# A change to a kernel

A Trainium2 kernel in Tile. Each change is traced through the code before it is run; then its result is given, and at the end why.

## The inputs

From the reference program:

~~~python
D_MODEL = 2048
BATCH = 1
SEQ = 256
DEPTH = 1
GRID_W = 64
CTX_LEN = 256
N_MOD = 6
SSD_HEAD_DIM = 64
SSD_HEADS = 32
SSD_WIDTH = SSD_HEADS * SSD_HEAD_DIM
SSD_GROUPS = 4
SSD_HPG = SSD_HEADS // SSD_GROUPS
SSD_STATE = 128
SSD_BC = SSD_GROUPS * SSD_STATE
SSD_CHUNK = 128
CONV_W = 4
CONV_PAD_LEFT = 2
LRU_WIDTH = D_MODEL
LRU_HEADS = 16
LRU_HEAD_DIM = LRU_WIDTH // LRU_HEADS
LRU_C = 8.0
FFN_HIDDEN = ((8 * D_MODEL + 2) // 3 + 255) // 256 * 256
IN_SIZES = (SSD_WIDTH, SSD_WIDTH, SSD_BC, SSD_BC, 2 * SSD_HEADS, LRU_WIDTH, LRU_WIDTH)
IN_COLS = sum(IN_SIZES)
IN_SPLITS = tuple(int(s) for s in np.cumsum(IN_SIZES)[:-1])
EPS = 1e-6
kernel_name = "hybrid_ssd_rglru_prefix_dit_block"
_first_inputs = setup_inputs
_narrow_inputs = setup_inputs
~~~

The reference program's inputs, by name, type and shape:

~~~text
x: float32 [1, 256, 2048]
c: float32 [1, 2048]
ctx: float32 [1, 256, 2048]
c_ctx: float32 [2048]
w_ada: float32 [1, 2048, 12288]
b_ada: float32 [1, 12288]
norm_mix: float32 [1, 2048]
norm_ffn: float32 [1, 2048]
w_in: float32 [1, 2048, 9280]
ssd_conv_w: float32 [1, 4, 3072]
ssd_conv_b: float32 [1, 3072]
ssd_dt_bias: float32 [1, 2, 32]
ssd_a_log: float32 [1, 2, 32]
ssd_d: float32 [1, 32]
ssd_norm: float32 [1, 2048]
w_out_ssd: float32 [1, 2048, 2048]
lru_conv_w: float32 [1, 4, 2048]
lru_conv_b: float32 [1, 2048]
lru_w_a: float32 [1, 2, 16, 128, 128]
lru_b_a: float32 [1, 2, 2048]
lru_w_x: float32 [1, 2, 16, 128, 128]
lru_b_x: float32 [1, 2, 2048]
lru_lambda: float32 [1, 2, 2048]
w_out_lru: float32 [1, 2048, 2048]
w_gate: float32 [1, 2048, 4096]
b_gate: float32 [1, 4096]
w_o: float32 [1, 2048, 2048]
ffn_w13: float32 [1, 2048, 11264]
ffn_w2: float32 [1, 5632, 2048]
final_norm: float32 [2048]
~~~

## The kernel

This version passes the check below. Parts that the changes do not touch are left out, as marked.

~~~python
# ... lines 1 to 3 stand in the diff
from concourse import mybir
from concourse._compat import with_exitstack
F32 = mybir.dt.float32
F32R = mybir.dt.float32r
AF = mybir.ActivationFunctionType
ALU = mybir.AluOpType
PSUM = bass.MemoryType.PSUM
P = 128
D = 2048
KT = D // P
T = 256
NH = 32
NG = 4
GRID_W = 64
ROWS = T // GRID_W
FH = 5632
FT = FH // P
# ... lines 21 to 26 stand in the diff
    ("lba", 32), ("lbx", 32), ("lam", 32), ("bgate", 32), ("c", 16), ("cc", 16),
]
COL = {}
_n = 0
for _k, _w in _COLS:
    COL[_k] = _n
# ... lines 33 to 46 stand in the diff
    cp = ctx.enter_context(tc.tile_pool(name="cp", bufs=1))
    wp = ctx.enter_context(tc.tile_pool(name="wp", bufs=4))
    tp = ctx.enter_context(tc.tile_pool(name="tp", bufs=2))
    big = ctx.enter_context(tc.tile_pool(name="big", bufs=1))
    pp = ctx.enter_context(tc.tile_pool(name="pp", bufs=2, space=PSUM))
    V = cp.tile([P, NCOL], F32, name="V")
    nc.sync.dma_start(V, vec)
    K = cp.tile([P, 3 * P + 2], F32, name="K")
    nc.sync.dma_start(K, cst)
    ident, mU, mL, sel = K[:, 0:P], K[:, P:2 * P], K[:, 2 * P:3 * P], K[:, 3 * P:3 * P + 2]
    DV = cp.tile([64, 2], F32, name="DV")
# ... lines 58 to 63 stand in the diff
    def col(name, i=0, n=1):
        o = COL[name] + i
        return V[:, o:o + n]
    T1 = big.tile([P, KT, 2 * T], F32R, name="T1")
    T2 = big.tile([P, KT, 2 * T], F32R, name="T2")
    yD = tc.dram_tile([KT, P, T], F32, name="yD")
# ... lines 70 to 75 stand in the diff
        return ps_tile("mm", name, 3)
    def lru_ps(name):
        return ps_tile("lru", name, 2)
    def ssd_ps(name):
        return ps_tile("ssd", name, 3)
# ... lines 81 to 87 stand in the diff
        dve.tensor_tensor(b, a, a, ALU.mult)
        dve.tensor_scalar(c, b, 1.0 / 17, None, ALU.mult)
        for k in (15, 13, 11, 9, 7, 5, 3):
            dve.scalar_tensor_tensor(c, c, 1.0 / k, b, ALU.add, ALU.mult)
        dve.scalar_tensor_tensor(a, c, 1.0, a, ALU.add, ALU.mult)
        dve.tensor_scalar(b, x, 0.0, None, ALU.max)
        dve.scalar_tensor_tensor(dst, a, 2.0, b, ALU.mult, ALU.add)
    def prep(job):
        job.w = []
        for k0 in range(0, job.kts, KP):
            n = min(KP, job.kts - k0)
            raw = wp.tile([P, KP, P], F32, tag="raw", name="raw", bufs=4)
            nc.sync.dma_start(raw[:, :n, :job.m], job.src[:, k0:k0 + n, :])
            if job.m < P:
                dve.memset(raw[:, :n, job.m:], 0.0)
            h = wp.tile([P, KP, P], F32R, tag="wh", name="wh", bufs=4)
            l = wp.tile([P, KP, P], F32R, tag="wl", name="wl", bufs=4)
# ... lines 105 to 110 stand in the diff
        for k in range(job.kts):
            h, l = job.w[k // KP]
            wh, wl = h[:, k % KP, :], l[:, k % KP, :]
            s, e = k == 0, k == last
            if job.mode == "both":
                pe.matmul(ps, wh, T1[:, k, :], start=s, stop=False)
                pe.matmul(ps, wh, T2[:, k, :], start=False, stop=False)
                pe.matmul(ps, wl, T1[:, k, :], start=False, stop=e)
            elif job.mode == "lat":
                pe.matmul(ps[:, :T], wh, T1[:, k, :T], start=s, stop=False)
                pe.matmul(ps[:, :T], wh, T2[:, k, :T], start=False, stop=False)
                pe.matmul(ps[:, :T], wl, T1[:, k, :T], start=False, stop=e)
            else:
# ... lines 124 to 139 stand in the diff
        dve.tensor_tensor(t, ps[:, :T], t, ALU.add)
        return t
    def split(dst, src):
        act.copy(dst[:, :T], src)
# ... lines 144 to 206 stand in the diff
            act.copy(pad[:, 1, 2:2 + T], ps[:, T:])
        else:
            act.copy(pad[:, :nseq, 2:2 + T], ps[:, :nseq * T].rearrange("p (s t) -> p s t", s=nseq))
# ... lines 210 to 281 stand in the diff
        wt = sd["wt"] = dk.tile([P, 7, 64], F32, name="wt")
        dec = sd["dec"] = dk.tile([P, 64], F32, name="dec")
        with tc.tile_pool(name="dp", bufs=1) as dp:
            x, t0, t1, t2, dt = (dp.tile([64, 2 * T], F32, name=f"dt{i}") for i in range(5))
# ... lines 286 to 292 stand in the diff
            on = ones[:64]
            o2 = t0
            dve.memset(o2, 1.0)
            ac = dp.tile([64, T], F32, name="ac")
            ex = dp.tile([64, P + T], F32, name="ex")
            f, b = slice(0, 32), slice(32, 64)
# ... lines 299 to 304 left out
            dve.memset(ex, 0.0)
            scan(ex[f, 0:P - 1][:, ::-1], da[f, 1:P][:, ::-1], P - 1, f)
            scan(ex[b, 1:P], da[b, P:2 * P - 1], P - 1, b)
            scan(ex[f, P:P + T - 1][:, ::-1], da[f, T + 1:2 * T][:, ::-1], T - 1, f)
            scan(ex[b, P + 1:P + T], da[b, T:2 * T - 1], T - 1, b)
# ... lines 310 to 316 stand in the diff
            pt = ssd_ps("pt")
            for i, src in enumerate((dt[:, 0:P], dt[:, P:T], ac[:, 0:P], ac[:, P:T],
                                     ex[:, 0:P], ex[:, P:2 * P], ex[:, 2 * P:])):
                pe.transpose(pt[:, 64 * i:64 * i + 64], src, ident[:64, :64])
            act.copy(wt.rearrange("p a b -> p (a b)"), pt[:, :7 * 64])
            dg = dp.tile([64, 64], F32, name="dg")
            dve.tensor_scalar(dg[f], ident[f, :64], ac[f, P - 1:P], None, ALU.mult)
# ... lines 324 to 335 stand in the diff
        def f(ps):
            gp = sd["gp"]
            Cm = sd["C"] = gp.tile([P, T], F32, tag="C", name="Cm", bufs=2)
            conv(ps, Cm.unsqueeze(1), col("cw", 4 * (20 + g), 4), col("cb", 20 + g), 1)
            sd["XS"] = gp.tile([P, 4, 2 * T], F32, tag="XS", name="XS", bufs=2)
        return f
    def xs_evac(g, t):
        def f(ps):
# ... lines 344 to 429 stand in the diff
                    for e in range(2):
# ... lines 431 to 485 stand in the diff
            act.activation(acc, t, AF.Square)
        else:
            act.activation(q, t, AF.Square)
            dve.tensor_tensor(acc, acc, q, ALU.add)
    def total_rstd(acc, name):
# ... lines 491 to 549 stand in the diff
            t = halves(ps, "wo")
# ... lines 551 to 574 stand in the diff
    def ffn_jobs(n):
# ... lines 576 to 606 stand in the diff
        return np.asarray(inputs[n])
    def ktiles(w):
        k, n = w.shape
        return w.reshape(k // P, P, n // P, P).transpose(2, 1, 0, 3)
# ... lines 611 to 614 left out
    z, xs, bc, dt, xr, yr = np.split(w_in, [2048, 4096, 5120, 5184, 7232], axis=1)
    w_ada = a("w_ada")[0]
    sh, sc = w_ada[:, :D], w_ada[:, D:2 * D]
    def ada(w):
# ... lines 619 to 634 left out
    x = a("x")[0].T.reshape(KT, P, T)
    cx = a("ctx")[0].T.reshape(KT, P, T)
    wa, wx = a("lru_w_a")[0], a("lru_w_x")[0]
    return [
        np.concatenate([x, cx], axis=2).transpose(1, 0, 2),
# ... lines 640 to 646 stand in the diff
        ktiles(a("ffn_w13")[0]), ktiles(a("ffn_w2")[0]),
    ]
def kernel(**inputs):
    import numpy as _np
    import concourse.bacc as _bacc
    import concourse.tile as _tile
# ... lines 653 to 656 left out
    for i, a in enumerate(_layout(inputs)):
        a = _np.ascontiguousarray(a)
        arrays[f"in_{i}_dram"] = a
        args.append(nc.dram_tensor(f"in_{i}_dram", a.shape, _mybir.dt.from_np(a.dtype), kind="ExternalInput").ap())
    args.append(nc.dram_tensor("out_0_dram", (P, KT, T), F32, kind="ExternalOutput").ap())
# ... lines 662 to 666 left out
~~~

## The check

Each version is built for the chip and then run in the instruction-level simulator with its race detector on. The run must end, and the outputs must be finite and agree with the reference within bounds. A version can fail by a data race, a semaphore race, a deadlock, NaN or inf, wrong values, a read of memory that it has not written, or a refusal by the build. The simulator fills memory that was never written with NaN and refuses most reads of bytes that still belong to an earlier tile. Tile gives a tile its slot at its first write; tiles of one tag take their slots in the order in which the code first writes them, while other ready work may be reordered; a deadlock over slots is found when the kernel is built. The race detector takes semaphore waits and drains, with what follows from them, as order. Queue order serves between TensorE's matmuls and transposes, except in the row-tile case below; on another engine it does not order a compute instruction's write after an earlier compute instruction's read, whatever the distance. It also counts as data races, when nothing orders them, two engines on one PSUM bank and 32-partition quadrant, reads included; two matmuls from different row tiles of one tiling mode into one bank and quadrant; and two Pool instructions in which different Q7 cores both read or both write the same 16 partitions, the cores being counted from each operand's start partition. A wait on an engine's compute instruction covers its earlier compute instructions. Most reads of SBUF or PSUM bytes last written under another tensor's name are refused, padding included.

## Change 1, to the kernel above

~~~diff
--- before.py
+++ after.py
@@ -1,3 +1,4 @@
+from collections import deque
 from contextlib import ExitStack
 import concourse.bass as bass
 import concourse.tile as tile
@@ -21,6 +22,7 @@
 EPS = 1e-6
 LRU_C = 8.0
 KP = 8
+N0 = 7
 _COLS = [
     ("nmix", 16), ("nffn", 16), ("fnorm", 16), ("ssdn", 16), ("bada", 96),
     ("cw", 96), ("cb", 24), ("dsk", 16), ("lcw", 64), ("lcb", 16),
@@ -33,14 +35,15 @@
     _n += _w
 NCOL = _n
 class Job:
-    def __init__(self, src, kts, mode, act, evac, m=P):
+    def __init__(self, src, kts, mode, act, evac, m=P, pre=None):
         self.src, self.kts, self.mode, self.act, self.evac, self.m = src, kts, mode, act, evac, m
+        self.pre = pre
         self.w = None
 @with_exitstack
 def hybrid_block(
     ctx: ExitStack, tc: tile.TileContext,
     xT, crow, vec, dtv, cst, w_ada_m, w_ada_r,
-    w_xr, w_xs, w_bc, w_dt, w_yr, w_z, w_gate, lru_w, w_os, w_ol, w_o, w13, w2, out,
+    w_x0, w_xr, w_xs, w_bc, w_dt, w_yr, w_z, w_gate, lru_w, w_os, w_ol, w_o, w13, w2, out,
 ):
     nc = tc.nc
     act, dve, pe = nc.scalar, nc.vector, nc.tensor
@@ -58,6 +61,7 @@
     nc.sync.dma_start(DV, dtv)
     ones = cp.tile([P, P], F32, name="ones")
     dve.memset(ones, 1.0)
+    junk = cp.tile([P, 1], F32, name="junk")
     epsb = cp.tile([P, 2], F32, name="epsb")
     dve.memset(epsb[:, 0:1], EPS)
     dve.memset(epsb[:, 1:2], 1e-30)
@@ -70,6 +74,13 @@
     rD = tc.dram_tile([KT, P, T], F32, name="rD")
     gD = tc.dram_tile([2 * KT, P, T], F32, name="gD")
     acD = tc.dram_tile([2, 2, NH, P], F32, name="acD")
+    prev = [None]
+    def fn(dst, src, func, **kw):
+        i = act.activation(dst, src, func, **kw).ins
+        if prev[0] is not None:
+            tc.add_manual_dep(i, prev[0].name, mybir.DependencyInfo(
+                mybir.DependencyClass.NoSync, mybir.DependencyReason.DATA), reason="table order")
+        prev[0] = i
     def ps_tile(tag, name, bufs):
         return pp.tile([P, 2 * T], F32, tag=tag, name=name, bufs=bufs)
     def mm_ps(name):
@@ -81,7 +92,7 @@
     def log1p_exp(dst, x, tmp):
         a, b, c = tmp
         dve.scalar_tensor_tensor(a, x, -1.0, x, ALU.mult, ALU.min)
-        act.activation(a, a, AF.Exp)
+        fn(a, a, AF.Exp)
         dve.tensor_scalar(b, a, 2.0, None, ALU.add)
         dve.reciprocal(c, b)
         dve.tensor_tensor(a, a, c, ALU.mult)
@@ -105,6 +116,8 @@
             act.copy(h[:, :n], raw[:, :n])
             dve.tensor_sub(l[:, :n], raw[:, :n], h[:, :n].bitcast(F32))
             job.w.append((h, l))
+        if job.pre:
+            job.pre()
     def product(job):
         ps = mm_ps("ps")
         last = job.kts - 1
@@ -124,16 +137,29 @@
                 a = job.act(k)
                 pe.matmul(ps, wh, a, start=s, stop=False, skip_group_check=True)
                 pe.matmul(ps[:, T:], wl, a[:, :T], start=False, stop=e, skip_group_check=True)
+        dbg[:] = job.w
         job.w = None
         job.evac(ps)
-    def run(jobs, ahead=2):
-        for j in jobs[:ahead]:
-            if j.w is None:
-                prep(j)
+    bg = deque()
+    dbg = []
+    def run(jobs, ahead=2, after=(), ada=(), every=1):
+        line = list(jobs) + list(after)
+        ada = deque(ada)
         for i, j in enumerate(jobs):
-            if i + ahead < len(jobs) and jobs[i + ahead].w is None:
-                prep(jobs[i + ahead])
+            for a in line[i:i + ahead + 1]:
+                if a.w is None:
+                    prep(a)
             product(j)
+            if i % every == every - 1 and ada:
+                ada_rest(ada.popleft())
+            for _ in range(2 if len(bg) > 7 else 1):
+                if bg:
+                    bg.popleft()()
+        for n in ada:
+            ada_rest(n)
+    def flush():
+        while bg:
+            bg.popleft()()
     def halves(ps, name):
         t = tp.tile([P, T], F32, tag="hv", name=name, bufs=4)
         act.copy(t, ps[:, T:])
@@ -144,63 +170,99 @@
         dve.tensor_sub(dst[:, T:], src, dst[:, :T].bitcast(F32))
     def rstd_of(ps, n, name):
         r = tp.tile([P, n], F32, tag="rstd", name=name, bufs=1)
-        act.activation(r, ps[:, :n], AF.Sqrt, bias=epsb[:, 0:1], scale=1.0 / D)
+        fn(r, ps[:, :n], AF.Sqrt, bias=epsb[:, 0:1], scale=1.0 / D)
         dve.reciprocal(r, r)
         return r
     MA = cp.tile([P, 4, KT], F32, name="MA")
-    SL = cp.tile([P, 32], F32, name="SL")
+    SL = cp.tile([P, 3, 32], F32, name="SL")
     with tc.tile_pool(name="st", bufs=1) as sp:
         X = sp.tile([P, KT, 2 * T], F32, name="X")
         for q in range(4):
             nc.sync.dma_start(X[:, 4 * q:4 * q + 4, :], xT[:, 4 * q:4 * q + 4, :])
         C = sp.tile([P, KT, 32], F32, name="C")
         dve.memset(C, 0.0)
-        act.activation(C[:, :, 0], col("c", 0, KT), AF.Silu)
-        act.activation(C[:, :, 1], col("cc", 0, KT), AF.Silu)
+        fn(C[:, :, 0], col("c", 0, KT), AF.Silu)
+        fn(C[:, :, 1], col("cc", 0, KT), AF.Silu)
         lt = [sp.tile([P, 32], F32, name=f"lt{i}") for i in range(4)]
         dve.tensor_scalar(lt[3], col("lam", 0, 32), -1.0, None, ALU.mult)
-        log1p_exp(SL, lt[3], lt[:3])
-        dve.tensor_scalar(SL, SL, -LRU_C, None, ALU.mult)
-        ssq = lru_ps("ssq")
-        for k in range(KT):
+        log1p_exp(lt[3], lt[3], lt[:3])
+        for i, m in enumerate((-LRU_C, -2 * LRU_C, LRU_C)):
+            dve.tensor_scalar(SL[:, i, :], lt[3], m, None, ALU.mult)
+        acc = sp.tile([P, 2 * T], F32, name="acc")
+        act.activation(acc, X[:, 0, :], AF.Square)
+        for k in range(1, KT):
             sq = sp.tile([P, 2 * T], F32, tag="sq", name="sq", bufs=2)
             act.activation(sq, X[:, k, :], AF.Square)
-            pe.matmul(ssq, ones, sq, start=k == 0, stop=k == KT - 1)
+            dve.tensor_tensor(acc, acc, sq, ALU.add)
+        ssq = lru_ps("ssq")
+        pe.matmul(ssq, ones, acc, start=True, stop=True)
         r1 = rstd_of(ssq, 2 * T, "r1")
-        for k in range(KT):
-            dve.tensor_tensor(X[:, k, :], X[:, k, :], r1, ALU.mult)
-        for j in range(KT):
-            pa = ssd_ps("pa")
+        ras = {}
+        def ada_mix(j):
+            pa = lru_ps("pa")
             for q in range(4):
-                w = sp.tile([P, 4, 2 * P], F32, tag="wa", name="wa", bufs=5)
+                w = sp.tile([P, 4, 2 * P], F32, tag="wa", name="wa", bufs=7)
                 nc.sync.dma_start(w, w_ada_m[j, :, 4 * q:4 * q + 4, :])
                 for g in range(4):
                     pe.matmul(pa[32 * g:32 * g + 32, :2 * P], C[:, 4 * q + g, :], w[:, g, :],
                               start=q == 0, stop=q == 3, tile_position=(0, 32 * g))
-            ra = sp.tile([P, 2 * P], F32, tag="ra", name="ra", bufs=2)
+            ra = ras[j] = sp.tile([P, 2 * P], F32, tag="ra", name="ra", bufs=3)
             act.copy(ra, pa[:, :2 * P])
+        def modulated(j):
+            dve.tensor_tensor(X[:, j, :], X[:, j, :], r1, ALU.mult)
+            ra = ras.pop(j)
             pb = lru_ps("pb")
-            pe.matmul(pb[:, 0:2], ra[:, :P], sel, start=True, stop=True)
-            pe.matmul(pb[:, 2:4], ra[:, P:], sel, start=True, stop=True)
-            dve.tensor_scalar(MA[:, 2:4, j], pb[:, 2:4], col("bada", j), None, ALU.add)
-            dve.tensor_scalar(MA[:, 0:2, j], pb[:, 0:2], col("bada", KT + j), 1.0, ALU.add, ALU.add)
-            dve.tensor_scalar(MA[:, 0:2, j], MA[:, 0:2, j], col("nmix", j), None, ALU.mult)
-            tt = sp.tile([P, 2 * T], F32, tag="tt", name="tt", bufs=2)
+            pe.transpose(pb[:, :P], ra[:, :P], ident)
+            pe.transpose(pb[:, P:2 * P], ra[:, P:], ident)
+            m = sp.tile([P, 2, 2], F32, tag="m", name="m", bufs=2)
+            dve.tensor_reduce(m, pb[:, :2 * P].rearrange("p (s g w) -> p s w g", s=2, g=4)[:, :, 0:2, :],
+                              mybir.AxisListType.X, ALU.add)
+            dve.tensor_scalar(MA[:, 2:4, j], m[:, 1, :], col("bada", j), None, ALU.add)
+            dve.tensor_scalar(m[:, 0, :], m[:, 0, :], col("bada", KT + j), 1.0, ALU.add, ALU.add)
+            dve.tensor_scalar(MA[:, 0:2, j], m[:, 0, :], col("nmix", j), None, ALU.mult)
+            tt = sp.tile([P, 2 * T], F32, tag="sq", name="tt", bufs=2)
             for s in range(2):
                 sl = slice(s * T, s * T + T)
                 sc, sh = MA[:, s, j:j + 1], MA[:, 2 + s, j:j + 1]
                 act.activation(T1[:, j, sl], X[:, j, sl], AF.Identity, bias=sh, scale=sc)
                 dve.tensor_scalar(tt[:, sl], X[:, j, sl], sc, sh, ALU.mult, ALU.add)
             dve.tensor_sub(T2[:, j, :], tt, T1[:, j, :].bitcast(F32))
+        ps0 = [mm_ps("ps0") for _ in range(3)] + [lru_ps("ps0")] + [ssd_ps("ps0") for _ in range(3)]
+        def slice_prep(k):
+            raw = wp.tile([P, KP, P], F32, tag="raw", name="raw0", bufs=4)
+            nc.sync.dma_start(raw[:, :N0], w_x0[k])
+            h = wp.tile([P, KP, P], F32R, tag="wh", name="wh0", bufs=4)
+            l = wp.tile([P, KP, P], F32R, tag="wl", name="wl0", bufs=4)
+            act.copy(h[:, :N0], raw[:, :N0])
+            dve.tensor_sub(l[:, :N0], raw[:, :N0], h[:, :N0].bitcast(F32))
+            return h, l
+        ada_mix(0)
+        ada_mix(1)
+        modulated(0)
+        for k in range(KT):
+            h, l = slice_prep(k)
+            if k + 2 < KT:
+                ada_mix(k + 2)
+            if k + 1 < KT:
+                modulated(k + 1)
+            for n in range(N0):
+                pe.matmul(ps0[n], h[:, n, :], T1[:, k, :], start=k == 0, stop=False)
+                pe.matmul(ps0[n], h[:, n, :], T2[:, k, :], start=False, stop=False)
+                pe.matmul(ps0[n], l[:, n, :], T1[:, k, :], start=False, stop=k == KT - 1)
+    for k in range(KT):
+        nc.gpsimd.dma_start(yD[k], T1[:, k, :T].bitcast(F32))
+        nc.gpsimd.dma_start(rD[k], T2[:, k, :T].bitcast(F32))
     ap_stack = ExitStack()
     ap = ap_stack.enter_context(tc.tile_pool(name="ap", bufs=1))
-    pads = [ap.tile([P, 2, T + 4], F32, name=f"pad{i}") for i in range(2)]
-    for p_ in pads:
-        dve.memset(p_, 0.0)
-    npad = [0]
+    sq1 = ap.tile([P, T], F32, name="sq1")
+    pads = []
+    def new_pads(pool, n):
+        pads[:] = [pool.tile([P, 2, T + 4], F32, name=f"pad{i}") for i in range(n)]
+        for p_ in pads:
+            dve.memset(p_, 0.0)
     def conv(ps, dst, w, b, nseq, colmajor=False):
-        pad = pads[npad[0] % 2]
-        npad[0] += 1
+        pad = pads[0]
+        pads.append(pads.pop(0))
         if colmajor:
             act.copy(pad[:, 0, 2:2 + T].rearrange("p (c r) -> p r c", r=ROWS),
                      ps[:, :T].rearrange("p (r c) -> p r c", r=ROWS))
@@ -210,72 +272,107 @@
         dve.tensor_scalar(dst, pad[:, :nseq, 0:T], w[:, 0:1], b, ALU.mult, ALU.add)
         for k in range(1, 4):
             dve.scalar_tensor_tensor(dst, pad[:, :nseq, k:k + T], w[:, k:k + 1], dst, ALU.mult, ALU.add)
+    MR = cp.tile([P, 64], F32, name="MR")
+    MP = cp.tile([P, 64, 2], F32, name="MP")
+    sc = cp.tile([P, D], F32, name="sc")
+    nc.sync.dma_start(sc, crow.partition_broadcast(P))
+    fn(sc, sc, AF.Silu)
+    def ada_rest(n):
+        for h in range(2):
+            raw = wp.tile([P, KP, P], F32, tag="raw", name="rawa", bufs=4)
+            rv = raw.rearrange("p a b -> p (a b)")
+            nc.sync.dma_start(rv, w_ada_r[n, :, h * 1024:h * 1024 + 1024])
+            dve.scalar_tensor_tensor(rv, rv, 1.0, sc[:, h * 1024:h * 1024 + 1024], ALU.mult, ALU.mult,
+                                     accum_out=MP[:, n, h:h + 1])
+        if n % 16 == 15:
+            s = slice(n - 15, n + 1)
+            dve.tensor_tensor(MR[:, s], MP[:, s, 0], MP[:, s, 1], ALU.add)
+            dve.tensor_tensor(MR[:, s], MR[:, s], col("bada", 32 + n - 15, 16), ALU.add)
     def gate_evac(n):
         def f(ps):
-            t = ap.tile([P, T], F32, tag="gt", name="gt", bufs=3)
+            t = ap.tile([P, T], F32, tag="ld", name="gt", bufs=4)
             act.copy(t, ps[:, :T])
+            if n == 0:
+                dve.tensor_scalar(t, t, 0.0, None, ALU.max)
+                for k, (h, l) in enumerate(dbg):
+                    nc.gpsimd.dma_start(gD[10 + 4 * k:14 + 4 * k].rearrange("a p t -> p a t"), h.bitcast(F32).rearrange("p (a b) c -> p a (b c)", a=4))
+                    nc.gpsimd.dma_start(gD[18 + 4 * k:22 + 4 * k].rearrange("a p t -> p a t"), l.bitcast(F32).rearrange("p (a b) c -> p a (b c)", a=4))
             nc.gpsimd.dma_start(gD[n], t)
         return f
     def gate_job(n):
         return Job(w_gate[n], KT, "lat", None, gate_evac(n))
     lru_stack = ExitStack()
     lp = lru_stack.enter_context(tc.tile_pool(name="lp", bufs=1))
+    new_pads(lp, 3)
     xcs = {}
     def lru_batch(tiles):
-        n = len(tiles)
-        R = lp.tile([P, 2, 2, 2 * T], F32, tag="R", name="R")
-        I = lp.tile([P, 2, 2, 2 * T], F32, tag="I", name="I")
-        A = lp.tile([P, 2, 2, 2 * T], F32, tag="A", name="A")
-        E = lp.tile([P, 2, 2, 2 * T], F32, tag="E", name="E")
-        for a, t in enumerate(tiles):
-            w = lp.tile([P, 4, P], F32, tag="lw", name="lw", bufs=2)
-            nc.gpsimd.dma_start(w, lru_w[t])
-            for d in range(2):
-                for g, (dst, bn) in enumerate(((R, "lba"), (I, "lbx"))):
-                    ps = lru_ps("lg")
-                    pe.matmul(ps, w[:, 2 * d + g, :], xcs[t], start=True, stop=True)
-                    act.activation(dst[:, a, d, :], ps, AF.Sigmoid, bias=col(bn, 16 * d + t))
-        ls = cp.tile([P, 2, 2, 2], F32, tag="ls", name="ls", bufs=2)
-        for a, t in enumerate(tiles):
-            for d in range(2):
-                s = SL[:, 16 * d + t:16 * d + t + 1]
-                dve.tensor_scalar(ls[:, a, d, 0:1], s, 2.0, None, ALU.mult)
-                dve.tensor_scalar(ls[:, a, d, 1:2], s, -1.0, None, ALU.mult)
-                act.activation(A[:, a, d, :], R[:, a, d, :], AF.Exp, scale=s)
-                act.activation(E[:, a, d, :], R[:, a, d, :], AF.Exp, scale=ls[:, a, d, 0:1])
-                act.activation(R[:, a, d, :], R[:, a, d, :], AF.Tanh, scale=ls[:, a, d, 1:2])
-        dve.scalar_tensor_tensor(E, E, 1.0, R, ALU.add, ALU.mult)
-        act.activation(E, E, AF.Sqrt, bias=epsb[:, 1:2])
-        for a, t in enumerate(tiles):
-            dve.tensor_tensor(I[:, a], I[:, a], xcs[t].unsqueeze(1).broadcast_to([P, 2, 2 * T]), ALU.mult)
-        dve.tensor_tensor(I, I, E, ALU.mult)
-        for a, t in enumerate(tiles):
-            lat, con = slice(0, T), slice(T, 2 * T)
-            dve.tensor_tensor_scan(R[:, a, 0, con], A[:, a, 0, con], I[:, a, 0, con], 0.0, ALU.mult, ALU.add)
-            dve.tensor_tensor_scan(R[:, a, 0, lat], A[:, a, 0, lat], I[:, a, 0, lat],
-                                   R[:, a, 0, 2 * T - 1:2 * T], ALU.mult, ALU.add)
-            dve.tensor_tensor_scan(R[:, a, 1, ::-1], A[:, a, 1, ::-1], I[:, a, 1, ::-1], 0.0, ALU.mult, ALU.add)
-            ro = lp.tile([P, T], F32, tag="ro", name="ro", bufs=2)
-            dve.tensor_tensor(ro.rearrange("p (r c) -> p c r", r=ROWS),
-                              R[:, a, 0, lat].rearrange("p (c r) -> p c r", r=ROWS),
-                              R[:, a, 1, lat].rearrange("p (c r) -> p c r", r=ROWS), ALU.add)
-            nc.gpsimd.dma_start(rD[t], ro)
-            del xcs[t]
+        st = {}
+        def gates(a):
+            def f():
+                if a == 0:
+                    st["R"] = lp.tile([P, 2, 2, 2 * T], F32, tag="R", name="R")
+                    st["I"] = lp.tile([P, 2, 2, 2 * T], F32, tag="I", name="I")
+                t = tiles[a]
+                w = lp.tile([P, 4, P], F32, tag="lw", name="lw", bufs=2)
+                nc.gpsimd.dma_start(w, lru_w[t])
+                for d in range(2):
+                    for g, (dst, bn) in enumerate((("R", "lba"), ("I", "lbx"))):
+                        ps = lru_ps("lg")
+                        pe.matmul(ps, w[:, 2 * d + g, :], xcs[t], start=True, stop=True)
+                        fn(st[dst][:, a, d, :], ps, AF.Sigmoid, bias=col(bn, 16 * d + t))
+            return f
+        def decays():
+            R = st["R"]
+            A = st["A"] = lp.tile([P, 2, 2, 2 * T], F32, tag="A", name="A")
+            E = st["E"] = lp.tile([P, 2, 2, 2 * T], F32, tag="E", name="E")
+            for a, t in enumerate(tiles):
+                for d in range(2):
+                    n = 16 * d + t
+                    fn(A[:, a, d, :], R[:, a, d, :], AF.Exp, scale=SL[:, 0, n:n + 1])
+                    fn(E[:, a, d, :], R[:, a, d, :], AF.Exp, scale=SL[:, 1, n:n + 1])
+                    fn(R[:, a, d, :], R[:, a, d, :], AF.Tanh, scale=SL[:, 2, n:n + 1])
+            dve.scalar_tensor_tensor(E, E, 1.0, R, ALU.add, ALU.mult)
+            I = st["I"]
+            for a, t in enumerate(tiles):
+                dve.tensor_tensor(I[:, a], I[:, a], xcs[t].unsqueeze(1).broadcast_to([P, 2, 2 * T]), ALU.mult)
+        def scans():
+            R, I, A, E = (st[k] for k in "RIAE")
+            fn(E, E, AF.Sqrt, bias=epsb[:, 1:2])
+            dve.tensor_tensor(I, I, E, ALU.mult)
+            for a, t in enumerate(tiles):
+                lat, con = slice(0, T), slice(T, 2 * T)
+                dve.tensor_tensor_scan(R[:, a, 0, con], A[:, a, 0, con], I[:, a, 0, con], 0.0, ALU.mult, ALU.add)
+                dve.tensor_tensor_scan(R[:, a, 0, lat], A[:, a, 0, lat], I[:, a, 0, lat],
+                                       R[:, a, 0, 2 * T - 1:2 * T], ALU.mult, ALU.add)
+                dve.tensor_tensor_scan(R[:, a, 1, ::-1], A[:, a, 1, ::-1], I[:, a, 1, ::-1], 0.0, ALU.mult, ALU.add)
+                ro = lp.tile([P, T], F32, tag="ro", name="ro", bufs=2)
+                dve.tensor_tensor(ro.rearrange("p (r c) -> p c r", r=ROWS),
+                                  R[:, a, 0, lat].rearrange("p (c r) -> p c r", r=ROWS),
+                                  R[:, a, 1, lat].rearrange("p (c r) -> p c r", r=ROWS), ALU.add)
+                nc.gpsimd.dma_start(rD[t], ro)
+                del xcs[t]
+        return [gates(0), gates(1), decays, scans]
     def xr_evac(t):
         def f(ps):
-            xc = lp.tile([P, 2 * T], F32, tag="xc", name="xc", bufs=4)
+            xc = lp.tile([P, 2 * T], F32, tag="xc", name="xc", bufs=7)
             conv(ps, xc.rearrange("p (s t) -> p s t", s=2), col("lcw", 4 * t, 4), col("lcb", t), 2, colmajor=True)
             xcs[t] = xc
             if t % 2:
-                lru_batch([t - 1, t])
+                bg.extend(lru_batch([t - 1, t]))
         return f
+    for t in range(N0):
+        xr_evac(t)(ps0[t])
+    ng = iter(range(2 * KT))
+    def gates_next(n):
+        return [gate_job(next(ng)) for _ in range(n)]
     jobs = []
-    for t in range(KT):
-        jobs.append(Job(w_xr[t], KT, "both", None, xr_evac(t)))
-        if t % 2:
-            jobs.append(gate_job(t // 2))
+    for t in range(N0, KT):
+        jobs += gates_next(2)
+        jobs.append(Job(w_xr[t - N0], KT, "both", None, xr_evac(t)))
+    jobs += gates_next(4)
     sd = {}
     def dt_evac(ps):
+        flush()
         lru_stack.close()
         sd["stack"] = ExitStack()
         dk = sd["stack"].enter_context(tc.tile_pool(name="dk", bufs=1))
@@ -286,7 +383,7 @@
             act.activation(x, ps[:64, :], AF.Identity, bias=DV[:, 0:1])
             log1p_exp(dt, x, (t0, t1, t2))
             na = dp.tile([64, 1], F32, name="na")
-            act.activation(na, DV[:, 1:2], AF.Exp)
+            fn(na, DV[:, 1:2], AF.Exp)
             dve.tensor_scalar(na, na, -1.0, None, ALU.mult)
             da = x
             dve.tensor_scalar(da, dt, na, None, ALU.mult)
@@ -310,7 +407,7 @@
             for c in range(2):
                 for d, pr in enumerate((f, b)):
                     nc.gpsimd.dma_start(acD[c, d], ac[pr, c * P:c * P + P])
-            act.activation(ex, ex, AF.Exp)
+            fn(ex, ex, AF.Exp)
             dve.tensor_tensor(ex[f, 0:P], ex[f, 0:P], dt[f, 0:P], ALU.mult)
             dve.tensor_tensor(ex[b, 0:P], ex[b, 0:P], dt[b, P:2 * P], ALU.mult)
             dve.tensor_tensor(ex[:, P:], ex[:, P:], dt[:, T:], ALU.mult)
@@ -324,12 +421,13 @@
             dve.tensor_scalar(dg[b], ident[b, :64], ac[b, P:P + 1], None, ALU.mult)
             pd = ssd_ps("pd")
             pe.matmul(pd[:, :64], on, dg, start=True, stop=True)
-            act.activation(dec, pd[:, :64], AF.Exp)
+            fn(dec, pd[:, :64], AF.Exp)
         sd["gp"] = sd["stack"].enter_context(tc.tile_pool(name="gp", bufs=1))
+        new_pads(sd["gp"], 2)
     def bs_evac(g):
         def f(ps):
             gp = sd["gp"]
-            B = sd["B"] = gp.tile([P, 2 * T], F32, tag="B", name="B", bufs=2)
+            B = sd["B"] = gp.tile([P, 2 * T], F32, tag="B", name="B", bufs=1)
             conv(ps, B.rearrange("p (s t) -> p s t", s=2), col("cw", 4 * (16 + g), 4), col("cb", 16 + g), 2)
         return f
     def cs_evac(g):
@@ -344,86 +442,96 @@
             i = 4 * g + t
             conv(ps, sd["XS"][:, t, :].rearrange("p (s t) -> p s t", s=2), col("cw", 4 * i, 4), col("cb", i), 2)
             if t == 3:
-                ssd_group(g)
+                bg.extend(ssd_group(g))
         return f
     def ssd_group(g):
         gp, wt, dec = sd["gp"], sd["wt"], sd["dec"]
         B, Cm, XS = sd["B"], sd["C"], sd["XS"]
-        for t in (B, Cm, XS):
-            act.activation(t, t, AF.Silu)
-        pb = ssd_ps("pB")
-        for q in range(4):
-            pe.transpose(pb[:, q * P:q * P + P], B[:, q * P:q * P + P], ident)
-        Bt = gp.tile([P, 4, P], F32, tag="Bt", name="Bt")
-        act.copy(Bt.rearrange("p a b -> p (a b)"), pb)
-        pc = ssd_ps("pC")
-        for c in range(2):
-            s = slice(c * P, c * P + P)
-            pe.matmul(pc[:, s], B[:, s], Cm[:, s], start=True, stop=True)
-        U = gp.tile([P, 2, P], F32, tag="U", name="U")
-        L = gp.tile([P, 2, P], F32, tag="L", name="L")
-        pcv = pc[:, :T].rearrange("p (c i) -> p c i", c=2)
-        dve.tensor_tensor(U, pcv, mU.unsqueeze(1).broadcast_to([P, 2, P]), ALU.mult)
-        dve.tensor_tensor(L, pcv, mL.unsqueeze(1).broadcast_to([P, 2, P]), ALU.mult)
         hs = (slice(8 * g, 8 * g + 8), slice(32 + 8 * g, 32 + 8 * g + 8))
-        def weighted(ps, blk, d, name):
-            o = gp.tile([P, 8, 64], F32, tag="xw", name=name, bufs=4)
-            dve.tensor_tensor(o, ps.rearrange("p (h c) -> p h c", h=8),
-                              wt[:, blk, hs[d]].unsqueeze(2).broadcast_to([P, 8, 64]), ALU.mult)
-            return o.rearrange("p h c -> p (h c)")
-        xt, xl, xc = [], [], [[], []]
-        for q in range(4):
-            px = ssd_ps("px")
-            for t in range(4):
-                pe.transpose(px[:, t * P:t * P + P], XS[:, t, q * P:q * P + P], ident)
-            if q < 2:
-                o = gp.tile([P, 4 * P], F32, tag="xt", name="xt", bufs=2)
-                act.copy(o, px)
-                xt.append(o)
-                xl.append(weighted(px, 4, q, "xl"))
-            else:
-                for d in range(2):
-                    xc[d].append(weighted(px, 3 + q, d, "xc"))
-        S = [[None, None], [None, None]]
-        for d in range(2):
-            p0 = ssd_ps("p0")
-            pe.matmul(p0, Bt[:, 2, :], xc[d][0], start=True, stop=False)
-            pe.matmul(p0, Bt[:, 3, :], xc[d][1], start=False, stop=True)
-            s0 = gp.tile([P, 4 * P], F32, tag="s0", name="s0", bufs=2)
-            act.copy(s0, p0)
-            p1 = ssd_ps("p1")
-            pe.matmul(p1, Bt[:, d, :], xl[d], start=True, stop=True)
-            s1 = gp.tile([P, 4 * P], F32, tag="s1", name="s1", bufs=2)
-            dve.tensor_tensor(s1.rearrange("p (h c) -> p h c", h=8), s0.rearrange("p (h c) -> p h c", h=8),
-                              dec[:, hs[d]].unsqueeze(2).broadcast_to([P, 8, 64]), ALU.mult)
-            dve.tensor_tensor(s1, p1, s1, ALU.add)
-            S[d][d], S[1 - d][d] = s0, s1
-        for u in range(2):
-            ys = []
-            for t in range(2):
-                ys.append(gp.tile([P, T], F32, tag="yt", name="yt", bufs=3))
+        st = {}
+        def heads(t):
+            return t.rearrange("p (h c) -> p h c", h=8)
+        def head_scale(t, d):
+            return t[:, hs[d]].unsqueeze(2).broadcast_to([P, 8, 64])
+        def products():
+            for t in (B, Cm, XS):
+                fn(t, t, AF.Silu)
+            pb = ssd_ps("pB")
+            for q in range(4):
+                pe.transpose(pb[:, q * P:q * P + P], B[:, q * P:q * P + P], ident)
+            Bt = st["Bt"] = gp.tile([P, 4, P], F32, tag="Bt", name="Bt")
+            act.copy(Bt.rearrange("p a b -> p (a b)"), pb)
+            pc = ssd_ps("pC")
             for c in range(2):
+                s = slice(c * P, c * P + P)
+                pe.matmul(pc[:, s], B[:, s], Cm[:, s], start=True, stop=True)
+            U = st["U"] = gp.tile([P, 2, P], F32, tag="U", name="U")
+            L = st["L"] = gp.tile([P, 2, P], F32, tag="L", name="L")
+            pcv = pc[:, :T].rearrange("p (c i) -> p c i", c=2)
+            dve.tensor_tensor(U, pcv, mU.unsqueeze(1).broadcast_to([P, 2, P]), ALU.mult)
+            dve.tensor_tensor(L, pcv, mL.unsqueeze(1).broadcast_to([P, 2, P]), ALU.mult)
+        def tokens(qs):
+            def weighted(ps, blk, d):
+                o = gp.tile([P, 4 * P], F32, tag="xw", name="xw", bufs=3)
+                dve.tensor_tensor(heads(o), heads(ps), head_scale(wt[:, blk], d), ALU.mult)
+                return o
+            def f():
+                for q in qs:
+                    px = ssd_ps("px")
+                    for t in range(4):
+                        pe.transpose(px[:, t * P:t * P + P], XS[:, t, q * P:q * P + P], ident)
+                    if q < 2:
+                        o = st["xt", q] = gp.tile([P, 4 * P], F32, tag="xt", name="xt", bufs=2)
+                        act.copy(o, px)
+                        st["xl", q] = weighted(px, 4, q)
+                    else:
+                        for d in range(2):
+                            st["xc", d, q - 2] = weighted(px, 3 + q, d)
+            return f
+        def context_states():
+            for d in range(2):
+                p0 = ssd_ps("p0")
+                pe.matmul(p0, st["Bt"][:, 2, :], st["xc", d, 0], start=True, stop=False)
+                pe.matmul(p0, st["Bt"][:, 3, :], st["xc", d, 1], start=False, stop=True)
+                s0 = gp.tile([P, 4 * P], F32, tag="s0", name="s0", bufs=2)
+                act.copy(s0, p0)
+                st["S", d, d] = s0
+        def carried_states():
+            for d in range(2):
+                p1 = ssd_ps("p1")
+                pe.matmul(p1, st["Bt"][:, d, :], st["xl", d], start=True, stop=True)
+                s1 = gp.tile([P, 4 * P], F32, tag="s1", name="s1", bufs=2)
+                dve.tensor_tensor(heads(s1), heads(st["S", d, d]), head_scale(dec, d), ALU.mult)
+                dve.tensor_tensor(s1, p1, s1, ALU.add)
+                st["S", 1 - d, d] = s1
+        def unit(u, c):
+            def f():
+                if c == 0:
+                    for t in range(2):
+                        st["y", t] = gp.tile([P, T], F32, tag="yt", name="yt", bufs=2)
+                U, L = st["U"], st["L"]
+                h0 = 8 * g + 4 * u
                 cs = slice(c * P, c * P + P)
                 AC = gp.tile([P, 2, 4, P], F32, tag="AC", name="AC", bufs=2)
-                h0 = 8 * g + 4 * u
                 nc.gpsimd.dma_start(AC.rearrange("p d h i -> p d (h i)"),
                                     acD[c, :, h0:h0 + 4, :].rearrange("d h i -> d (h i)").partition_broadcast(P))
                 CE = gp.tile([P, 2, 4, P], F32, tag="CE", name="CE", bufs=1)
-                act.activation(CE, AC, AF.Exp)
+                fn(CE, AC, AF.Exp)
                 CEv = CE.rearrange("p d h i -> p (d h) i")
                 dve.tensor_tensor(CEv, CEv, Cm[:, cs].unsqueeze(1).broadcast_to([P, 8, P]), ALU.mult)
-                E = gp.tile([P, 4, P], F32, tag="E", name="E", bufs=2)
+                E = gp.tile([P, 4, P], F32, tag="E", name="E", bufs=1)
                 G = gp.tile([P, 4, P], F32, tag="G", name="G", bufs=1)
                 for h in range(4):
-                    hh = 8 * g + 4 * u + h
-                    hb = 32 + hh
-                    dve.tensor_scalar(E[:, h], AC[:, 0, h], wt[:, 2 + c, hh:hh + 1], None, ALU.subtract)
+                    hf, hb = h0 + h, 32 + h0 + h
+                    dve.tensor_scalar(E[:, h], AC[:, 0, h], wt[:, 2 + c, hf:hf + 1], None, ALU.subtract)
                     dve.scalar_tensor_tensor(E[:, h], AC[:, 1, h], wt[:, 2 + c, hb:hb + 1], E[:, h],
                                              ALU.subtract, ALU.min)
-                    dve.tensor_scalar(G[:, h], U[:, c], wt[:, c, hh:hh + 1], None, ALU.mult)
+                fn(E, E, AF.Exp)
+                for h in range(4):
+                    hf, hb = h0 + h, 32 + h0 + h
+                    dve.tensor_scalar(G[:, h], U[:, c], wt[:, c, hf:hf + 1], None, ALU.mult)
                     dve.scalar_tensor_tensor(G[:, h], L[:, c], wt[:, c, hb:hb + 1], G[:, h],
                                              ALU.mult, ALU.add)
-                act.activation(E, E, AF.Exp)
                 dve.tensor_tensor(G, G, E, ALU.mult)
                 for t in range(2):
                     py = ssd_ps("py")
@@ -431,55 +539,25 @@
                         h = 2 * t + e
                         xs = slice((4 * u + h) * 64, (4 * u + h) * 64 + 64)
                         o = py[64 * e:64 * e + 64, :P]
-                        pe.matmul(o, xt[c][:, xs], G[:, h], start=True, stop=False)
-                        pe.matmul(o, S[c][0][:, xs], CE[:, 0, h], start=False, stop=False)
-                        pe.matmul(o, S[c][1][:, xs], CE[:, 1, h], start=False, stop=True)
+                        pe.matmul(o, st["xt", c][:, xs], G[:, h], start=True, stop=False)
+                        pe.matmul(o, st["S", c, 0][:, xs], CE[:, 0, h], start=False, stop=False)
+                        pe.matmul(o, st["S", c, 1][:, xs], CE[:, 1, h], start=False, stop=True)
                     i = 4 * g + 2 * u + t
-                    dve.scalar_tensor_tensor(ys[t][:, cs], XS[:, 2 * u + t, cs], col("dsk", i), py[:, :P],
+                    dve.scalar_tensor_tensor(st["y", t][:, cs], XS[:, 2 * u + t, cs], col("dsk", i), py[:, :P],
                                              ALU.mult, ALU.add)
-            for t in range(2):
-                nc.gpsimd.dma_start(yD[4 * g + 2 * u + t], ys[t])
+                    if c:
+                        nc.gpsimd.dma_start(yD[i], st["y", t])
+            return f
+        return ([products, tokens((2, 3)), context_states, tokens((0, 1)), carried_states]
+                + [unit(u, c) for u in range(2) for c in range(2)])
     jobs.append(Job(w_dt, KT, "both", None, dt_evac, m=64))
-    ng = 8
+    jobs += gates_next(4)
     for g in range(NG):
         jobs.append(Job(w_bc[g], KT, "both", None, bs_evac(g)))
         jobs.append(Job(w_bc[4 + g], KT, "lat", None, cs_evac(g)))
         for t in range(4):
             jobs.append(Job(w_xs[4 * g + t], KT, "both", None, xs_evac(g, t)))
-            if g and t != 1:
-                jobs.append(gate_job(ng))
-                ng += 1
-    while ng < 32:
-        jobs.append(gate_job(ng))
-        ng += 1
-    run(jobs)
-    for k in range(KT):
-        dve.tensor_copy(T1[:, k, T:], T2[:, k, :T].bitcast(F32))
-    sd["stack"].close()
-    ap_stack.close()
-    qp = ctx.enter_context(tc.tile_pool(name="qp", bufs=1))
-    T3 = qp.tile([P, KT, 2 * T], F32R, name="T3")
-    sq1 = qp.tile([P, T], F32, name="sq1")
-    X2 = qp.tile([P, KT, T], F32, name="X2")
-    nc.sync.dma_start(X2, xT[:, :, :T])
-    sc = qp.tile([P, D], F32, name="sc")
-    nc.sync.dma_start(sc, crow.partition_broadcast(P))
-    act.activation(sc, sc, AF.Silu)
-    ld_stack = ExitStack()
-    ldp = ld_stack.enter_context(tc.tile_pool(name="ldp", bufs=4))
-    MR = cp.tile([P, 64], F32, name="MR")
-    MP = cp.tile([P, 64, 2], F32, name="MP")
-    def ada_rest(n):
-        for h in range(2):
-            raw = wp.tile([P, KP, P], F32, tag="raw", name="rawa", bufs=4)
-            rv = raw.rearrange("p a b -> p (a b)")
-            nc.sync.dma_start(rv, w_ada_r[n, :, h * 1024:h * 1024 + 1024])
-            dve.scalar_tensor_tensor(rv, rv, 1.0, sc[:, h * 1024:h * 1024 + 1024], ALU.mult, ALU.mult,
-                                     accum_out=MP[:, n, h:h + 1])
-        if n % 16 == 15:
-            s = slice(n - 15, n + 1)
-            dve.tensor_tensor(MR[:, s], MP[:, s, 0], MP[:, s, 1], ALU.add)
-            dve.tensor_tensor(MR[:, s], MR[:, s], col("bada", 32 + n - 15, 16), ALU.add)
+    jobs += gates_next(4)
     def square_sum(t, acc, first):
         q = tp.tile([P, T], F32, tag="sqt", name="sqt", bufs=2)
         if first:
@@ -491,59 +569,64 @@
         ps = lru_ps(name)
         pe.matmul(ps[:, :T], ones, acc, start=True, stop=True)
         return rstd_of(ps, T, name + "r")
-    def z_evac(i):
-        y = ldp.tile([P, T], F32, tag="ld", name="yl", bufs=4)
-        nc.gpsimd.dma_start(y, yD[i])
+    def loads(*srcs):
+        ts = []
+        def f():
+            for src in srcs:
+                t = ap.tile([P, T], F32, tag="ld", name="ldt", bufs=4)
+                nc.gpsimd.dma_start(t, src)
+                ts.append(t)
+        return ts, f
+    def z_job(i):
+        ys, pre = loads(yD[i])
         def f(ps):
             t = halves(ps, "zt")
-            act.activation(t, t, AF.Silu)
-            dve.tensor_tensor(t, t, y, ALU.mult)
+            fn(t, t, AF.Silu)
+            dve.tensor_tensor(t, t, ys[0], ALU.mult)
             square_sum(t, sq1, i == 0)
             g = col("ssdn", i)
             act.activation(T2[:, i, :T], t, AF.Copy, scale=g)
             dve.scalar_tensor_tensor(T2[:, i, T:], t, g, T2[:, i, :T].bitcast(F32), ALU.mult, ALU.subtract)
-        return f
-    def yr_evac(i):
-        r = ldp.tile([P, T], F32, tag="ld", name="rl", bufs=4)
-        nc.gpsimd.dma_start(r, rD[i])
+        return Job(w_z[i], KT, "packed", h_act, f, pre=pre)
+    def yr_job(i):
+        rs, pre = loads(rD[i])
         def f(ps):
             t = halves(ps, "yt")
-            act.activation(t, t, AF.Gelu_apprx_tanh)
-            dve.tensor_tensor(t, t, r, ALU.mult)
+            fn(t, t, AF.Gelu_apprx_tanh)
+            dve.tensor_tensor(t, t, rs[0], ALU.mult)
             split(T3[:, i, :], t)
-        return f
+        return Job(w_yr[i], KT, "packed", h_act, f, pre=pre)
     def h_act(k):
         return T1[:, k, :]
-    jobs = []
-    for i in range(KT):
-        jobs.append(Job(w_yr[i], KT, "packed", h_act, yr_evac(i)))
-    for i in range(KT):
-        def f(ps, i=i, g=z_evac(i)):
-            g(ps)
-            ada_rest(i)
-        jobs.append(Job(w_z[i], KT, "packed", h_act, f))
-    run(jobs)
+    z_jobs = [z_job(i) for i in range(KT)]
+    yr_jobs = [yr_job(i) for i in range(KT)]
+    run(jobs, after=z_jobs, ada=range(32), every=2)
+    for k in range(KT):
+        dve.tensor_copy(T1[:, k, T:], T2[:, k, :T].bitcast(F32))
+    run(z_jobs, after=yr_jobs)
     rs1 = total_rstd(sq1, "rs1")
+    flush()
+    sd["stack"].close()
+    qp = ctx.enter_context(tc.tile_pool(name="qp", bufs=1, side="right"))
+    T3 = qp.tile([P, KT, 2 * T], F32R, name="T3")
+    X2 = qp.tile([P, KT, T], F32, name="X2")
+    nc.sync.dma_start(X2, xT[:, :, :T])
     def mix_jobs(n):
-        gs = ldp.tile([P, T], F32, tag="ld", name="gsl", bufs=4)
-        gr = ldp.tile([P, T], F32, tag="ld", name="grl", bufs=4)
-        nc.gpsimd.dma_start(gs, gD[n])
-        nc.gpsimd.dma_start(gr, gD[KT + n])
+        gg, pre = loads(gD[n], gD[KT + n])
         st = {}
         def fs(ps):
-            act.activation(gs, gs, AF.Sigmoid, bias=col("bgate", n))
-            act.activation(gr, gr, AF.Sigmoid, bias=col("bgate", KT + n))
+            gs, gr = gg
+            fn(gs, gs, AF.Sigmoid, bias=col("bgate", n))
+            fn(gr, gr, AF.Sigmoid, bias=col("bgate", KT + n))
             st["o"] = t = halves(ps, "os")
             dve.tensor_tensor(t, t, rs1, ALU.mult)
             dve.tensor_tensor(t, t, gs, ALU.mult)
         def fr(ps):
             t, o = halves(ps, "or"), st["o"]
-            dve.tensor_tensor(t, t, gr, ALU.mult)
+            dve.tensor_tensor(t, t, gg[1], ALU.mult)
             dve.tensor_tensor(t, t, o, ALU.add)
             split(T1[:, n, :], t)
-            ada_rest(16 + 2 * n)
-            ada_rest(17 + 2 * n)
-        return [Job(w_os[n], KT, "packed", lambda k: T2[:, k, :], fs),
+        return [Job(w_os[n], KT, "packed", lambda k: T2[:, k, :], fs, pre=pre),
                 Job(w_ol[n], KT, "packed", lambda k: T3[:, k, :], fr)]
     def wo_evac(i):
         def f(ps):
@@ -551,24 +634,12 @@
             dve.scalar_tensor_tensor(X2[:, i, :], t, MR[:, i:i + 1], X2[:, i, :], ALU.mult, ALU.add)
             square_sum(X2[:, i, :], sq1, i == 0)
         return f
-    jobs = []
+    mixj = []
     for n in range(KT):
-        jobs += mix_jobs(n)
+        mixj += mix_jobs(n)
     for i in range(KT):
-        jobs.append(Job(w_o[i], KT, "packed", h_act, wo_evac(i)))
-    run(jobs)
-    rs2 = total_rstd(sq1, "rs2")
-    sg = cp.tile([P, KT], F32, name="sg")
-    dve.tensor_scalar(sg, MR[:, 32:48], 1.0, None, ALU.add)
-    dve.tensor_tensor(sg, sg, col("nffn", 0, KT), ALU.mult)
-    for k in range(KT):
-        t = tp.tile([P, T], F32, tag="hv", name="h2", bufs=4)
-        dve.tensor_tensor(t, X2[:, k, :], rs2, ALU.mult)
-        dve.tensor_scalar(t, t, sg[:, k:k + 1], MR[:, 16 + k:17 + k], ALU.mult, ALU.add)
-        split(T1[:, k, :], t)
-    ld_stack.close()
-    fp = ctx.enter_context(tc.tile_pool(name="fp", bufs=1))
-    T4 = fp.tile([P, FT - 2 * KT, 2 * T], F32R, name="T4")
+        mixj.append(Job(w_o[i], KT, "packed", h_act, wo_evac(i)))
+    run(yr_jobs, after=mixj, ada=range(32, 40), every=2)
     def f_act(k):
         t = (T2, T3, T4)[k // KT]
         return t[:, k % KT, :]
@@ -576,31 +647,48 @@
         st = {}
         def fg(ps):
             st["g"] = t = halves(ps, "fg")
-            act.activation(t, t, AF.Silu)
+            fn(t, t, AF.Silu)
         def fu(ps):
             t = halves(ps, "fu")
             dve.tensor_tensor(t, t, st["g"], ALU.mult)
             split(f_act(n), t)
-            if n < 16:
-                ada_rest(48 + n)
         return [Job(w13[n], KT, "packed", h_act, fg), Job(w13[FT + n], KT, "packed", h_act, fu)]
     def w2_evac(i):
         def f(ps):
             t = halves(ps, "w2")
             dve.scalar_tensor_tensor(X2[:, i, :], t, MR[:, 48 + i:49 + i], X2[:, i, :], ALU.mult, ALU.add)
-            square_sum(X2[:, i, :], sq1, i == 0)
+            square_sum(X2[:, i, :], sq2, i == 0)
+            act.activation(X2[:, i, :], X2[:, i, :], AF.Copy, scale=col("fnorm", i))
         return f
-    jobs = []
+    ffnj = []
     for n in range(FT):
-        jobs += ffn_jobs(n)
+        ffnj += ffn_jobs(n)
     for i in range(KT):
-        jobs.append(Job(w2[i], FT, "packed", f_act, w2_evac(i)))
-    run(jobs)
-    rs3 = total_rstd(sq1, "rs3")
+        ffnj.append(Job(w2[i], FT, "packed", f_act, w2_evac(i)))
+    run(mixj[:2 * KT], after=mixj[2 * KT:], ada=range(40, 44), every=8)
+    fn(junk, epsb[:, 0:1], AF.Sqrt)
+    run(mixj[2 * KT:], after=ffnj, ada=range(44, 48), every=3)
+    sg = cp.tile([P, KT], F32, name="sg")
+    dve.tensor_scalar(sg, MR[:, 32:48], 1.0, None, ALU.add)
+    dve.tensor_tensor(sg, sg, col("nffn", 0, KT), ALU.mult)
+    rs2 = total_rstd(sq1, "rs2")
     for k in range(KT):
-        dve.scalar_tensor_tensor(X2[:, k, :], X2[:, k, :], col("fnorm", k), rs3, ALU.mult, ALU.mult)
-        if k % 4 == 3:
-            nc.sync.dma_start(out[:, k - 3:k + 1, :], X2[:, k - 3:k + 1, :])
+        t = tp.tile([P, T], F32, tag="hv", name="h2", bufs=4)
+        dve.scalar_tensor_tensor(t, X2[:, k, :], sg[:, k:k + 1], rs2, ALU.mult, ALU.mult)
+        sh = MR[:, 16 + k:17 + k]
+        act.activation(T1[:, k, :T], t, AF.Identity, bias=sh)
+        dve.scalar_tensor_tensor(T1[:, k, T:], t, sh, T1[:, k, :T].bitcast(F32), ALU.add, ALU.subtract)
+    ap_stack.close()
+    fp = ctx.enter_context(tc.tile_pool(name="fp", bufs=1))
+    T4 = fp.tile([P, FT - 2 * KT, 2 * T], F32R, name="T4")
+    sq2 = fp.tile([P, T], F32, name="sq2")
+    run(ffnj[:2 * FT], after=ffnj[2 * FT:], ada=range(48, 64), every=5)
+    fn(junk, epsb[:, 0:1], AF.Sqrt)
+    run(ffnj[2 * FT:])
+    rs3 = total_rstd(sq2, "rs3")
+    for k in range(0, KT, 4):
+        dve.tensor_tensor(X2[:, k:k + 4, :], X2[:, k:k + 4, :], rs3.unsqueeze(1).broadcast_to([P, 4, T]), ALU.mult)
+        (nc.sync, nc.gpsimd)[k // 4 % 2].dma_start(out[:, k:k + 4, :], X2[:, k:k + 4, :])
 def _layout(inputs):
     import numpy as np
     def a(n):
@@ -640,7 +728,7 @@
         a("c")[0], vec, dtv, cst,
         np.concatenate([ada(sc), ada(sh)], axis=3),
         w_ada[:, 2 * D:].T.reshape(64, P, D),
-        ktiles(xr), ktiles(xs), ktiles(bc), dt.reshape(KT, P, 64).transpose(1, 0, 2),
+        xr[:, :N0 * P].reshape(KT, P, N0, P), ktiles(xr[:, N0 * P:]), ktiles(xs), ktiles(bc), dt.reshape(KT, P, 64).transpose(1, 0, 2),
         ktiles(yr), ktiles(z), ktiles(a("w_gate")[0]),
         np.stack([wa[0], wx[0], wa[1], wx[1]], axis=2).transpose(0, 1, 2, 3),
         ktiles(a("w_out_ssd")[0]), ktiles(a("w_out_lru")[0]), ktiles(a("w_o")[0]),
~~~

### Trace

1. Hunks in diff order.
- Imports, `N0 = 7`, `Job.pre`, new argument `w_x0`, tiles `junk` and a larger `SL`.
- `fn` chains activations through NoSync edges.
- `product` stores `dbg[:] = job.w`. `run` gains `after`, `ada`, `every` and the queue `bg`.
- The `st` pool: `acc`, `wa` bufs 7, transposes for `pb`, reduce into `m`, seven `ps0` accumulators in tags mm/lru/ssd.
- Dumps of `T1`/`T2` into `yD`/`rD`; `pads` per pool.
- `ada_rest` moved up, with `sc` in `cp`.
- `gate_evac`: tag `ld`, and for `n == 0` a max with 0 plus dumps of weight tiles into `gD`.
- LRU work split into queued closures; `xc` bufs 7; gate jobs handed out by `gates_next`.
- SSD split into nine closures; `B` bufs 1, `xw` bufs 3.
- z/yr/mix jobs load through `loads`; FFN and final norm reordered; `_layout` splits `xr` into `w_x0` and the rest.

2. SBUF during the `st` pool, in bytes per partition.
- `st`: X 32768, C 2048, lt 512, acc 2048, sq 4096, wa 28672, ra 3072, m 64: 73280.
- big 65536; wp 49152; tp 8192 (hv 4096, rstd 2048, sqt 2048).
- `cp`, from `NCOL` = 536 and with `sc` 8192: about 13984.
- Sum about 210144, against roughly 208 KiB (212992) by the Trainium skill's SBUF page. It fits by about 2.8 KB.
- Later, `ap` 5120 + `lp` 59488, and `ap` 5120 + `dk` 2048 + `gp` 65600 = 72768, each stay below 73280.

3. PSUM: tags mm 3, lru 2, ssd 3 fill eight banks. Can `ps0[3]` in tag lru starve `pa`/`pb`? Order of first writes: ssq, pa0, pa1, pb0, pa2, pb1, then `ps0[3]` at k = 0. After that one slot alternates: `pa` is freed by `act.copy(ra, ...)`, `pb` by the reduce. `ra` has 3 buffers and at most two wait unread. No cycle.

4. Modulation: quadrant g of `pa` holds rows 32g and 32g+1 for lat and ctx. After the transposes, the view `p (s g w) -> p s w g` restricted to w 0:2 is reduced over g into `m[:, s, w]`. s = 0 is scale and gets `bada` KT+j plus 1 and then `nmix`; s = 1 is shift. This matches the removed `sel` products. The reduce takes one PSUM input on VectorE, which is legal.

5. `SL`: multipliers -8, -16, +8 replace the old s, 2s and -s. Equal.

6. Do `xc` slots run out? Seven are written before `run`, and `bg` then holds 12 closures. Jobs 0 and 1 are gates, and each pops two, so all of batch (0,1) is issued. Job 2 is xr tile 7, the eighth `xc`, and takes slot 0, already freed. Tile 8 at job 5 takes `xc1`; tile 11 at job 14 needs `xc4`, whose `decays` is the eleventh closure, popped at job 5. Closed.

7. `B` has one buffer. Group 0's push leaves two closures at group 1's push, and those two are popped there. So `bs_evac(2)` is written before group 1's `products`. The write of the new `B` waits for those Silu, transposes and matmuls; none of them needs the new `B`, and `bs_evac` holds no `fn`. It waits without a cycle.

8. `xw` with three buffers: order is xc(0,0), xc(1,0), xc(0,1), xc(1,1). The fourth needs the first released, by the first `p0` matmul, which needs only xc(0,0) and `Bt`. Slots for ssd: px2, px3, p0 make three. Closed.

9. `ld` with four buffers. At a mix job `fs` of n, tiles gs/gr of n and of n+1 are live: four. The pair for n+2 is loaded at the next `os` job, after `fr` of n. At the join, yr14, yr15 and mix 0's pair make four. z12 is prepared at z10, while `bg`, 4 long after the last gate, empties at z3, so `yD[12..15]` are already written. Closed.

10. The dumps. `yD[k]` and `rD[k]` are filled from `T1`/`T2` and later rewritten by `unit` and `scans` for all 16 rows; Tile orders the rewrites. For gate 0, `dbg` holds two (h, l) pairs. h goes to rows 10..13 and 14..17, l to 18..21 and 22..25, each side [P, 4, 256]. The shapes match and the rows are in range. The last reader of the weight tiles becomes a DMA; that DMA needs only h or l, so job 2's preparation waits and then proceeds.

11. `dve.tensor_scalar(t, t, 0.0, None, ALU.max)` for n = 0 does alter a result. `gD[0]` should hold the raw gate product, which `fs` passes through Sigmoid with `bgate`. Negative entries become 0. So one of the 32 gate tiles is wrong. Whether this alone exceeds the bound is not printed, but no line undoes it.

12. Are all gate rows written? `ng = iter(range(2 * KT))` yields 0..31. The calls are:
- `for t in range(N0, KT): jobs += gates_next(2)`: t = 7..15, nine trips, 18 gates (0..17).
- `jobs += gates_next(4)` after that loop: 18..21.
- `jobs += gates_next(4)` after the `w_dt` job: 22..25.
- `jobs += gates_next(4)` after the group loop, at function indentation: 26..29.

The total is 30. The removed code closed with `while ng < 32`, which guaranteed 32. The new group loop appends only bc and xs jobs. With `N0` = 6 the first loop would give 20 and the total 32; with 7, gates 30 and 31 are never made.

13. Does another line fill `gD[30]` or `gD[31]`? `gate_evac(n)` writes only row n, and the dump stops at row 25. Nothing else printed writes `gD`.

14. Are they read? `mix_jobs(n)` has `loads(gD[n], gD[KT + n])` for n in range(KT). n = 14 reads `gD[30]` and n = 15 reads `gD[31]`. The load is `nc.gpsimd.dma_start(t, src)` in `pre`. Both DRAM rows have no writer, so the read returns the NaN fill. If nothing stopped it at the load, `fn(gr, gr, AF.Sigmoid, ...)` would pass it on to `T1[:, 14, :]` and, through `w_o`, to every output. This holds on every schedule.

15. Remaining places. `rs1`, `rs2`, `rs3` share the single `rstd` slot in program order. `T3` is referenced by a closure and defined before `run(yr_jobs, ...)`. `ada` covers 0..31, 32..39, 40..43, 44..47 and 48..63, each completed by the trailing loop of `run`. `fnorm` is applied after the square of `X2`, so rs3 is unchanged. `w_x0` is [16, 128, 7, 128], matching `raw[:, :N0]`.

16. Weighing. Two faults are certain: the max on gate 0, seen only at the final comparison if it exceeds the bound, and the loads of two `gD` rows that no instruction writes. The loads are met first, during mix tiles 14 and 15; NaN would be their consequence. The forecast is a failure by reading DRAM that was never written.

Verdict before the run: it reads memory that it has not written, or goes out of bounds (chance of passing: 3 in 100).

### Result

The version produced NaN or inf.

~~~text
NonfiniteError: gD_88 has 32768 nan elements, 100%
~~~

## Trying a fix

Steps 12 to 14 found this: the message's 32768 NaN elements in gD_88 are one row of 128 by 256, `gD[30]` or `gD[31]`, for which no gate job exists. The final batch must exhaust `ng`. Step 11's max on gate 0, a separate slip, is removed too.

~~~diff
--- before.py
+++ after.py
@@ -294,5 +294,4 @@
             act.copy(t, ps[:, :T])
             if n == 0:
-                dve.tensor_scalar(t, t, 0.0, None, ALU.max)
                 for k, (h, l) in enumerate(dbg):
                     nc.gpsimd.dma_start(gD[10 + 4 * k:14 + 4 * k].rearrange("a p t -> p a t"), h.bitcast(F32).rearrange("p (a b) c -> p a (b c)", a=4))
@@ -558,5 +557,5 @@
         for t in range(4):
             jobs.append(Job(w_xs[4 * g + t], KT, "both", None, xs_evac(g, t)))
-    jobs += gates_next(4)
+    jobs += [gate_job(n) for n in ng]
     def square_sum(t, acc, first):
         q = tp.tile([P, T], F32, tag="sqt", name="sqt", bufs=2)
~~~

The last batch now makes gates 26 to 31, so all 32 rows have a writer before `mix_jobs` loads them, and row 0 keeps its raw product. No tile is added; the two extra jobs pop two more `bg` closures, and z0 and z1 leave two `ld` slots for gates. The dumps into rows 10 to 25 remain and are rewritten in order. The remaining risk is a later wrong value that the NaN hid. Chance of passing: 88 in 100.

The patched version passed the check.

The pass confirms that the missing gate writers brought the NaN; the patched version was not run on a chip. The patch cures this; of the change's lines it takes back only the clamp of gate 0. "No tile is added" holds for tags and buffers only: the two extra gate jobs take further tiles in the existing ones. That "the final batch must exhaust `ng`" is too strong: two more gates in an earlier batch would also give rows 30 and 31 a writer. The removal of the max on gate 0 was not tested alone, so its effect is unproven.

## Why change 1 failed

The deciding rule is the check's statement that never-written memory holds NaN; the missing writer comes from the code. Before the change, the loop `while ng < 32` made up whatever count the batches left. A chip would be harmed too (not run): the two gates would be sigmoids of whatever DRAM held.

The trace in hindsight. The forecast named the right fault, but under another head: the verdict said a read of unwritten memory, and the run reported NaN, because that read returned the fill. Steps 12 to 14 decided it. Two small errors. Step 15 says that each `ada` range is completed by the trailing loop of `run`; in fact that loop finds nothing left. The first run has 64 jobs with `every=2`, which is 32 calls, and the later runs also reach all of theirs inside the main loop. Step 16 says "during mix tiles 14 and 15"; `run` prepares `line[i:i + ahead + 1]` with `ahead=2`, so `pre` of tiles 14 and 15 is issued at the `w_os` jobs of tiles 13 and 14. Whether the clamp of gate 0 in step 11 would exceed the bound stays open: the failing run stopped at the NaN, and the patched version no longer has the clamp.

To carry over. When a change replaces a fill-to-the-end loop such as `while ng < 32` with fixed batches, or moves a constant such as `N0` that sets the trip count of such batches, sum the batches and compare the total with every row that is read later.
